# Reordering the hand-over from the output projection to the Strassen-style gate/up products: the slot of the last early weight tile, the order in which the rounded activation blocks are made, and step 0 on SP, PE, ACT and DVE

A Trainium2 kernel in raw Bass, reviewed for correctness before it was run.

## The reference

~~~python
import jax, jax.numpy as jnp
from jax import lax
import numpy as np
D_MODEL = 2048
BATCH = 1
SEQ = 512
DEPTH = 1
DEC_BATCH = 1
DEC_SEQ = 32
PAST_LEN = 256
CHUNK = 64
N_META = 16
MIX_WIDTH = D_MODEL
HEAD_DIM = 128
ATTN_WIDTH = MIX_WIDTH // 2
CONV_WIDTH = MIX_WIDTH - ATTN_WIDTH
N_HEADS = ATTN_WIDTH // HEAD_DIM
CONV_GROUP = 128
CONV_K = 3
D_FF = ((8 * D_MODEL // 3 + 255) // 256) * 256
IN_WIDTH = 3 * ATTN_WIDTH + 3 * CONV_WIDTH
SPLITS = [ATTN_WIDTH, 2 * ATTN_WIDTH, 3 * ATTN_WIDTH, 3 * ATTN_WIDTH + CONV_WIDTH, 3 * ATTN_WIDTH + 2 * CONV_WIDTH]
Q_BLOCK = 128
EPS = 1e-6
SB_SCALE = HEAD_DIM ** -0.5
kernel_name = "hymba_stickbreak_shortconv_stream_step"
def rms_norm(x, g):
    xf = x.astype(jnp.float32)
    y = xf * lax.rsqrt(jnp.mean(xf * xf, axis=-1, keepdims=True) + EPS)
    return (y * g.astype(jnp.float32)).astype(x.dtype)
def group_rms_norm(x, g, group):
    shp = x.shape
    n_grp = shp[-1] // group
    y = rms_norm(x.reshape(shp[:-1] + (n_grp, group)), g.reshape(n_grp, group))
    return y.reshape(shp)
def sb_attend(q, k, v, q_pos, k_pos):
    z = jnp.einsum('bqhd,bkhd->bhqk', q, k).astype(jnp.float32) * SB_SCALE
    visible = (k_pos[None, :] < q_pos[:, None])[None, None]
    log_1m_beta = jnp.where(visible, jax.nn.log_sigmoid(-z), 0.0)
    after = lax.cumsum(log_1m_beta, axis=3, reverse=True) - log_1m_beta
    w = jnp.where(visible, jnp.exp(jax.nn.log_sigmoid(z) + after), 0.0)
    return jnp.einsum('bhqk,bkhd->bqhd', w.astype(v.dtype), v)
def sb_attention_prompt(q, k, v):
    b, n, h, dh = q.shape
    n_blk = -(-n // Q_BLOCK)
    pad = n_blk * Q_BLOCK - n
    padw = ((0, 0), (0, pad), (0, 0), (0, 0))
    qp, kp, vp = jnp.pad(q, padw), jnp.pad(k, padw), jnp.pad(v, padw)
    pos = jnp.arange(n_blk * Q_BLOCK)
    q_blocks = qp.reshape(b, n_blk, Q_BLOCK, h, dh).transpose(1, 0, 2, 3, 4)
    pos_blocks = pos.reshape(n_blk, Q_BLOCK)
    out = lax.map(lambda a: sb_attend(a[0], kp, vp, a[1], pos), (q_blocks, pos_blocks))
    return out.transpose(1, 0, 2, 3, 4).reshape(b, n_blk * Q_BLOCK, h, dh)[:, :n]
def sb_attention_cached(q, k, v, k_cache, v_cache):
    p, t = k_cache.shape[1], q.shape[1]
    keys = jnp.concatenate([k_cache.astype(k.dtype), k], axis=1)
    vals = jnp.concatenate([v_cache.astype(v.dtype), v], axis=1)
    return sb_attend(q, keys, vals, p + jnp.arange(t), jnp.arange(p + t))
def short_conv(u, state, w):
    t = u.shape[1]
    ext = jnp.concatenate([state.astype(u.dtype), u], axis=1)
    y = sum(ext[:, i:i + t] * w[i].astype(u.dtype) for i in range(CONV_K))
    return y, ext[:, -(CONV_K - 1):]
def layer(h, attend, conv_state, w_in, w_out, conv_w, g_pre_mix, g_post_mix, g_attn_out,
          g_conv_out, g_pre_ffn, g_post_ffn, w_gate, w_up, w_down):
    b, t, _ = h.shape
    xn = rms_norm(h, g_pre_mix)
    proj = jnp.einsum('btd,de->bte', xn, w_in)
    q, k, v, gate_b, gate_c, conv_in = jnp.split(proj, SPLITS, axis=-1)
    q = q.reshape(b, t, N_HEADS, HEAD_DIM)
    k = k.reshape(b, t, N_HEADS, HEAD_DIM)
    v = v.reshape(b, t, N_HEADS, HEAD_DIM)
    attn = attend(q, k, v).reshape(b, t, ATTN_WIDTH)
    conv_y, conv_last = short_conv(gate_c * conv_in, conv_state, conv_w)
    mix = jnp.concatenate([group_rms_norm(attn, g_attn_out, HEAD_DIM),
                           group_rms_norm(gate_b * conv_y, g_conv_out, CONV_GROUP)], axis=-1)
    h = h + rms_norm(jnp.einsum('bte,ed->btd', mix, w_out), g_post_mix)
    xf = rms_norm(h, g_pre_ffn)
    ff = jax.nn.silu(jnp.einsum('btd,df->btf', xf, w_gate)) * jnp.einsum('btd,df->btf', xf, w_up)
    h = h + rms_norm(jnp.einsum('btf,fd->btd', ff, w_down), g_post_ffn)
    return h, k, v, conv_last
def setup_inputs(seed: int = 0) -> dict:
    key = jax.random.key(seed)
    ks = jax.random.split(key, 20)
    f32 = jnp.float32
    def nrm(k, shape, scale):
        return jax.random.normal(k, shape, f32) * scale
    def gain(k, shape):
        return 1.0 + 0.05 * jax.random.normal(k, shape, f32)
    return {
        "x_prompt": nrm(ks[0], (BATCH, SEQ, D_MODEL), 1.0),
        "x_sample": nrm(ks[1], (DEC_BATCH, DEC_SEQ, D_MODEL), 1.0),
        "cache_k": nrm(ks[2], (DEPTH, DEC_BATCH, PAST_LEN, N_HEADS, HEAD_DIM), 1.0),
        "cache_v": nrm(ks[3], (DEPTH, DEC_BATCH, PAST_LEN, N_HEADS, HEAD_DIM), 1.0),
        "state_conv": nrm(ks[4], (DEPTH, DEC_BATCH, CONV_K - 1, CONV_WIDTH), 1.0),
        "meta": nrm(ks[5], (N_META, D_MODEL), 1.0),
        "w_in": nrm(ks[6], (DEPTH, D_MODEL, IN_WIDTH), D_MODEL ** -0.5),
        "w_out": nrm(ks[7], (DEPTH, MIX_WIDTH, D_MODEL), MIX_WIDTH ** -0.5),
        "conv_w": nrm(ks[8], (DEPTH, CONV_K, CONV_WIDTH), CONV_K ** -0.5),
        "g_pre_mix": gain(ks[9], (DEPTH, D_MODEL)),
        "g_post_mix": gain(ks[10], (DEPTH, D_MODEL)),
        "g_attn_out": gain(ks[11], (DEPTH, ATTN_WIDTH)),
        "g_conv_out": gain(ks[12], (DEPTH, CONV_WIDTH)),
        "g_pre_ffn": gain(ks[13], (DEPTH, D_MODEL)),
        "g_post_ffn": gain(ks[14], (DEPTH, D_MODEL)),
        "w_gate": nrm(ks[15], (DEPTH, D_MODEL, D_FF), D_MODEL ** -0.5),
        "w_up": nrm(ks[16], (DEPTH, D_MODEL, D_FF), D_MODEL ** -0.5),
        "w_down": nrm(ks[17], (DEPTH, D_FF, D_MODEL), D_FF ** -0.5),
    }
def reference(x_prompt, x_sample, cache_k, cache_v, state_conv, meta, w_in, w_out, conv_w,
              g_pre_mix, g_post_mix, g_attn_out, g_conv_out, g_pre_ffn, g_post_ffn,
              w_gate, w_up, w_down):
    b = x_prompt.shape[0]
    hp = jnp.concatenate([jnp.broadcast_to(meta.astype(x_prompt.dtype)[None], (b, N_META, D_MODEL)),
                          x_prompt], axis=1)
    hs = x_sample
    zero_conv = jnp.zeros((b, CONV_K - 1, CONV_WIDTH), hp.dtype)
    kp_l, vp_l, cp_l, ks_l, vs_l, cs_l = [], [], [], [], [], []
    for l in range(DEPTH):
        params = (w_in[l], w_out[l], conv_w[l], g_pre_mix[l], g_post_mix[l], g_attn_out[l],
                  g_conv_out[l], g_pre_ffn[l], g_post_ffn[l], w_gate[l], w_up[l], w_down[l])
        hp, kp, vp, cp = layer(hp, sb_attention_prompt, zero_conv, *params)
        kc, vc = cache_k[l], cache_v[l]
        hs, ks_, vs_, cs_ = layer(hs, lambda q, k, v: sb_attention_cached(q, k, v, kc, vc),
                                  state_conv[l], *params)
        kp_l.append(kp); vp_l.append(vp); cp_l.append(cp)
        ks_l.append(ks_); vs_l.append(vs_); cs_l.append(cs_)
    y_prompt = hp[:, N_META:]
    y_sample = hs
    new_k_prompt = jnp.stack(kp_l)
    new_v_prompt = jnp.stack(vp_l)
    new_conv_prompt = jnp.stack(cp_l)
    new_k_sample = jnp.stack(ks_l)
    new_v_sample = jnp.stack(vs_l)
    new_conv_sample = jnp.stack(cs_l)
    return (y_prompt, y_sample, new_k_prompt, new_v_prompt, new_conv_prompt,
            new_k_sample, new_v_sample, new_conv_sample)
_drawn_inputs = setup_inputs
def setup_inputs(seed=0):
    import zlib
    import numpy as np
    out = dict(_drawn_inputs(seed))
    spreads = {}
    factors = {}
    for name, (base, spread) in spreads.items():
        noise = np.random.default_rng([zlib.crc32(name.encode()), seed]).standard_normal(out[name].shape)
        drawn = base * np.exp(spread * noise) if base else spread * noise
        out[name] = __import__('jax').numpy.asarray(drawn.astype(out[name].dtype))
    for name, factor in factors.items():
        out[name] = (out[name] * factor).astype(out[name].dtype)
    return out
~~~

## The kernel before

This version passed the check below.

Parts that the change does not touch are left out, as marked.

~~~python
from contextlib import ExitStack
import concourse.bass as bass
from concourse import mybir
F32 = mybir.dt.float32
F32R = mybir.dt.float32r
ALU = mybir.AluOpType
ACT = mybir.ActivationFunctionType
P = 128
EPS = 1e-6
def build_layer(nc, x_prompt, x_sample, cache_k, cache_v, state_conv, meta, w_in, w_out, conv_w,
                g_pre_mix, g_post_mix, g_attn_out, g_conv_out, g_pre_ffn, g_post_ffn,
                w_gate, w_up, w_down,
                y_prompt, y_sample, new_k_prompt, new_v_prompt, new_conv_prompt,
                new_k_sample, new_v_sample, new_conv_sample, h_scratch):
    D = x_prompt.shape[2]
    SEQ = x_prompt.shape[1]
    NMETA = meta.shape[0]
    TP = NMETA + SEQ
    TS = x_sample.shape[1]
    T = TP + TS
    HALF = T // 2
    LATE = slice(NMETA, T)
    LHALF = (T - NMETA) // 2
    KC = D // P
    HEADS = cache_k.shape[3]
    GROUPS = conv_w.shape[2] // P
    PAST = cache_k.shape[2]
    DFF = w_gate.shape[2]
    TAIL = TP % P
    MAIN = TP - TAIL
    QB = MAIN // P
    SCALE = float(P) ** -0.5
    assert ((T - NMETA) % 4, QB, TAIL, TS, PAST, HEADS, GROUPS) == (0, 4, 16, 32, 2 * P, 8, 8)
    TK = 8
    LEAD = 3
    SLOTS = 4
    PAIR_T = 12
    IN_T = PAIR_T * (HEADS + GROUPS) // 2
    OUT_T = 4 * KC + 6
    CH_OUT = IN_T // 2
    T_OUT = IN_T
    T_FF = IN_T + OUT_T
    KH = KC // 2
    TH = (T - NMETA) // 2
    TL = 2 * TH
    FF = DFF // P
    STEPS = FF
    RING_T = 4
    B11, B21, T2, T3, T1, T4, B22 = range(7)
    A11, A12, S2, S3, S1, A22, S4 = range(7)
    KBS = [4, 4, 4, 4, 3, 3]
    NQ = KC // 4
    DSTEPS = NQ * len(KBS)
    ALL = STEPS + DSTEPS
    XD = 12
    assert 2 * sum(KBS) == FF and KH == 8 and TL == T - NMETA and max(KBS) == 4
    BANK = 512
# ... lines 58 to 60 left out
    ZW = B3 + queries_of[3]
    BC = B1 + queries_of[1]
    BNN = BC + 2 * TS
    BTT = BNN + TS
# ... lines 65 to 67 left out
    C_STATE, C_CONVW = 0, 16
    C_PREMIX, C_POSTMIX = 40, 56
    C_ATTN, C_CONV = 72, 80
    C_PREFFN, C_POSTFFN = 88, 104
    NCOL = 120
    with ExitStack() as ctx:
        slab = ctx.enter_context(nc.sbuf_tensor("slab", [P, 212736 // 4], F32))
# ... lines 75 to 77 left out
        def sem(name):
            return ctx.enter_context(nc.semaphore(name))
# ... lines 80 to 85 left out
        RAW = 2 * TK * P
# ... lines 87 to 119 left out
        kc_tok = kc_tok_f.rearrange("p (j d) -> p j d", j=2)
        vc = vc_f.rearrange("p (j d) -> p j d", j=2)
        ulast = ulast_f.rearrange("p (a g) -> p a g", a=4)
        mx_hi, mx_lo = ([sb_at(f"mx_{part}{t}", 17408 * (2 * p + t), [P, KC, TH], F32R) for t in range(2)]
                        for p, part in enumerate(("hi", "lo")))
        XS_AT = {A11: 0, A12: 2, S2: 1, S3: 3, S1: 4, A22: 5, S4: 6}
        xs = [sb_at(f"xs{x}", 17408 * XS_AT[x], [P, 2, KH, TH], F32R) for x in range(7)]
        s2_raw = sb_at("s2_raw", 69632, [P, KH, TH])
        s1_raw = sb_at("s1_raw", 112640, [P, KH, TH])
        second_panel = sb_at("second_panel", 104448, [P, KH, 2 * P])
        panels = [sb_at("panel0", 121856, [P, KH, 2 * P]), sb_at("panel1", 173056, [P, KH, 2 * P]),
                  sb_at("panel2", 181248, [P, KH, 2 * P])]
        t2_raw = sb_at("t2_raw", 130048, [P, KH, P])
        m1, u2, m7 = ([sb_at(f"{name}_{odd}", (at, at_odd)[odd], [P, TH]) for odd in range(2)]
                      for name, at, at_odd in (("m1", 134144, 171264), ("u2", 135232, 209024), ("m7", 170176, 136320)))
        t_hi = sb_at("t_hi", 137408, [P, RING_T, KH * P], F32R)
        t_lo = sb_at("t_lo", 153792, [P, RING_T, KH * P], F32R)
        h2_sq = [sb_at(f"h2_sq{t}", (0, 52224)[t], [P, KC, TH]) for t in range(2)]
        gate = sb_at("gate", 189440, [P, 4, TH])
# ... lines 139 to 141 left out
        XD_AT = [0, 1, 4, 5, 2, 3, 6, 7, 8, 9, 10, 11]
        HID_OF = {A11: 1, A12: 2, S2: 5, S3: 0, S1: 4, A22: 3, S4: 6}
# ... lines 144 to 146 left out
        LASTC = KC - 4
# ... lines 148 to 154 left out
        ff_scr = [nc.dram_tensor(f"ff_{part}_scr", (P, 7, FF // 2, TH), F32, kind="Internal").ap()
# ... lines 156 to 162 left out
        RING = 8
# ... lines 164 to 169 left out
        ps = ctx.enter_context(nc.psum_tensor("ps", [P, 8, 512], F32))
# ... lines 171 to 304 left out
        UNITS = (QB + 1) * (KC // 4)
        def rows_of(j):
            return P if j < QB else TS
        def turn_no(u, is_y):
            before_h = max(0, u - 2) if not is_y else min(UNITS, u + 3)
            return u + before_h
        def turned_bank(u, is_y):
            return ps[:, 1 + turn_no(u, is_y) % 7, :]
        block = ctx.enter_context(nc.Block())
        WIDER = 8
        def out_tile(phase, k):
            return 4 * phase[1] + k if phase[0] == 4 else -1
        def raw_slot(phase, k):
            if out_tile(phase, k) == 4 * KC + 4:
                return t2_raw[:, :, :].rearrange("p k n -> p (k n)")
            if out_tile(phase, k) >= WIDER and k % 4 >= 2:
                return raw_more[:, (k % 2) * TK * P:(k % 2 + 1) * TK * P]
            return w_raw[:, (k % 2) * TK * P:(k % 2 + 1) * TK * P]
        def raw_loaded(phase, k):
            o = out_tile(phase, k)
            if o >= WIDER:
                in_place = (o - WIDER) // 4 + 1
                if k % 4 >= 2:
                    return out_loaded[k % 2], 16 * in_place
                return w_loaded[k % 2], 16 * (loads_of((4, WIDER // 4, T_OUT), k % 2 - 2) + in_place)
            return w_loaded[k % 2], 16 * loads_of(phase, k)
        def round_weights(phase, k):
# ... lines 332 to 338 left out
        def rest_of_weights(phase, k, engine=nc.vector):
            t = tile_no(phase, k)
            engine.wait_ge(hi_ready, t + 1)
            engine.tensor_tensor(w_lo[:, k % SLOTS, :], raw_slot(phase, k),
                                 w_hi[:, k % SLOTS, :].bitcast(F32), ALU.subtract).then_inc(lo_ready, 1)
        def multiply(slot, nk, width, col, x_hi, x_lo, x_at, out, ks, first, last):
            half = out.shape[2]
# ... lines 346 to 360 left out
        LAST = STEPS - 1
        first_pair = [sum(KBS[:b]) for b in range(len(KBS) + 1)]
        EARLY = 3
        PRE = 2 * EARLY
# ... lines 365 to 413 left out
        AW = HEADS * P
        h_scr = h_scratch
        @block.sync
        def _(sp):
# ... lines 418 to 421 left out
                sp.dma_start(x_tok[0][NMETA:P, f], xp[0:P - NMETA, f]).then_inc(x_loaded[0][h], 16)
                for j in range(1, QB):
                    sp.dma_start(x_tok[j][:, f], xp[j * P - NMETA:(j + 1) * P - NMETA, f])\
                      .then_inc(x_loaded[j][h], 16)
                sp.dma_start(x_tok[QB][0:TAIL, f], xp[SEQ - TAIL:SEQ, f]).then_inc(x_loaded[QB][h], 16)
                sp.dma_start(x_tok[QB][TAIL:TAIL + TS, f], x_sample[0][:, f]).then_inc(x_loaded[QB][h], 16)
            def load(phase, k, src):
                t = tile_no(phase, k)
                o = out_tile(phase, k)
                if o >= WIDER + 4:
                    sp.wait_ge(lo_ready, t - 3)
                elif o >= WIDER + 2:
                    sp.wait_ge(n1_ready, HEADS + GROUPS)
                elif not known(t) or t >= 2:
                    sp.wait_ge(lo_ready, t - 1)
                dst = raw_slot(phase, k).rearrange("p (k n) -> p k n", k=src.shape[-2])
                sp.dma_start(dst, src).then_inc(raw_loaded(phase, k)[0], 16)
            def load_pair(p, bases):
                phase = (PAIR_T, p, 0)
# ... lines 441 to 446 left out
            HEAD_COLS = (2 * AW, AW, 0)
            CONV_COLS = (3 * AW, 3 * AW + GROUPS * P, 3 * AW + 2 * GROUPS * P)
# ... lines 449 to 494 left out
            def load_panel(step, half):
                _, loaded, _ = panel_of(step, half)
                if step < STEPS:
                    src = gate_up[step % 2][:, KH * half:KH * (half + 1), step // 2 * 2 * P:(step // 2 + 1) * 2 * P]
                else:
                    b, m = (step - STEPS) // NQ, (step - STEPS) % NQ
                    src = w_down_v[:, half, first_pair[b]:first_pair[b + 1], 4 * P * m:4 * P * (m + 1)]
                sp.dma_start(panel_view(step, half), src).then_inc(loaded, 16)
            sp.wait_ge(lo_ready, T_FF - 2)
            load_panel(0, 0)
            sp.wait_ge(lo_ready, T_FF)
            load_panel(0, 1)
            def store_hidden(j):
                sp.wait_ge(hid_split, j + 1)
                for part, src in enumerate((hid_hi, hid_lo)):
                    sp.dma_start(ff_scr[part][:, :, j, :], src[:, :, :].bitcast(F32)).then_inc(hid_stored, 16)
            for step in range(1, ALL):
                if step == 1:
                    sp.wait_ge(tile_lo, ring(0, T1) + 1)
                elif step > 2:
                    sp.wait_ge(tile_lo, ring(step - 2, B22) + 1)
                load_panel(step, 0)
                if step == 1:
                    sp.wait_ge(xs_lo, 6)
                    sp.wait_ge(s_made, 4)
                else:
                    sp.wait_ge(tile_lo, ring(step - 1, T1) + 1)
                load_panel(step, 1)
                if step == LAST + 3:
                    store_hidden(FF // 2 - 1)
                if step > 3 and step % 2 == 0 and step // 2 - 2 < FF // 2 - 1:
                    store_hidden(step // 2 - 2)
                if step == ALL - NQ + 1:
# ... lines 528 to 537 left out
        def _(pe):
            acts = (act_hi, act_lo)
            halves_of_tile = (list(range(TK // 2)), list(range(TK // 2, TK)))
            def chunk(phase, k, no, points, late=False):
# ... lines 542 to 544 left out
                for half in range(2):
                    pe.wait_ge(lo_ready, tile_no(phase, k + half) + 1)
                    for part in range(2):
                        mm = multiply((k + half) % SLOTS, TK, P, 0, *acts, TK * half, out,
# ... lines 549 to 556 left out
            for c in range(KC + 3):
# ... lines 558 to 572 left out
                if c >= 3:
                    k = c - 3
                    if k % TK == 0:
                        pe.wait_ge(lo_ready, k // TK + 1)
                    pe.wait_ge(x_ready, k + 1)
                    mm = multiply(k // TK, TK, P, 0, act_hi, act_lo, k // TK * TK, acc[0], [k % TK],
# ... lines 579 to 583 left out
            def input_sums():
                pe.wait_ge(diag_ready, 1)
                for j in range(QB + 1):
                    n = P if j < QB else TAIL + TS
                    mm = nc.tensor.matmul((bank_a, bank_b)[j // 4][:, j % 4 * P:j % 4 * P + n], neg1[0:n, :],
                                          buf_e[0:n, j * P:j * P + n], start=j % 4 == 0, stop=True,
                                          skip_group_check=True)
                mm.then_inc(ms_ready, 1)
            def row_sums(added_up, made, total, square):
                pe.wait_ge(added_up, KC - 1)
                for part, x in enumerate((total, square)):
                    if part:
                        pe.wait_ge(made, KC)
                    for h, bank in enumerate((bank_a, bank_b)):
                        mm = nc.tensor.matmul(bank[:, 0:LHALF], neg1[:, :], x[:, h * LHALF:(h + 1) * LHALF],
                                              start=part == 0, stop=part == 1)
                mm.then_inc(ms_ready, 1)
            def into(out, w, x, start=False):
                return nc.tensor.matmul(out, w, x, start=start, stop=True, skip_group_check=True)
# ... lines 603 to 766 left out
            def out_sums(t):
                for part, (x, added_up) in enumerate(((buf_g[:, tokens_of(t)], (sq_added, (KC - 1) * (t + 1))),
# ... lines 769 to 771 left out
                    mm = nc.tensor.matmul(ps[:, 4 + 2 * t, 0:TH], neg1[:, :], x, start=part == 0, stop=part == 1)
                mm.then_inc(ms_ready, 1)
            pe.wait_ge(chunk_copied, CH_OUT)
            lag = 2
            for c in range(KC + lag):
                for e, k in ((0, c), (1, c - lag)):
                    if not 0 <= k < KC:
                        continue
                    if k % TK == 0:
                        pe.wait_ge(lo_ready, T_OUT + 2 * e + k // TK + 1)
                    if e == 0:
                        pe.wait_ge(*mix_chunk(c))
# ... lines 784 to 786 left out
            for e in range(2, 2 * KC):
# ... lines 788 to 791 left out
                for half in range(2):
                    pe.wait_ge(lo_ready, T_OUT + 2 * e + half + 1)
                    out_part(e, half, list(range(TK)))
                if e == KC:
                    out_sums(0)
                if e == KC + 9:
                    pe.wait_ge(h2_summed, 4)
                    nc.tensor.matmul(ps[:, 5, 0:TH], neg1[:, :], h2_sq[0][:, 0, :], start=True, stop=True)\
                        .then_inc(ms_ready, 1)
            out_sums(1)
            def pre_product(k):
                step, q = k // 2, k % 2
                pe.wait_ge(lo_ready, T_OUT + 4 * KC + k + 1)
                pe.wait_ge(xs_lo, 3 if q else 2)
                pe.wait_ge(out_copied, 2 * KC)
                hi, lo = (w[:, k % SLOTS, :].rearrange("p (k n) -> p k n", k=TK) for w in (w_hi, w_lo))
# ... lines 808 to 813 left out
            def h2_sums(g):
# ... lines 815 to 817 left out
                if g == 3:
                    mm.then_inc(ms_ready, 1)
            def keep_busy(n, bank):
                for _ in range(n):
                    nc.tensor.matmul(ps[:, bank, 0:TH], neg1_r[:, :], xs[A11][:, 0, 0, :], start=True, stop=True,
# ... lines 823 to 830 left out
            for g in range(2):
                h2_sums(g)
            pre_product(3)
            for g in range(2, 4):
                h2_sums(g)
            pre_product(4)
            pe.wait_ge(ms_log, 5)
            pre_product(5)
            pe.wait_ge(rstd_ready, 5)
            keep_busy(48, 2)
            for ready, n in (((s_made, 1), 18), ((s_made, 2), 16), ((xs_lo, 4), 16), ((s_made, 3), 15)):
                pe.wait_ge(*ready)
                keep_busy(n, 2)
            def product(out, i, x, begins, ends):
                hi, lo = tile_of(t_hi, i), tile_of(t_lo, i)
                for k in range(KH):
                    for w, part in ((hi, 0), (hi, 1), (lo, 0)):
                        mm = nc.tensor.matmul(out, w[:, k, :], xs[x][:, part, k, :],
                                              start=begins and k == 0 and w is hi and part == 0,
                                              stop=k == KH - 1 and w is lo, skip_group_check=True)
                mm.then_inc(product_done, 1)
            xs_needed = {A11: 1, A12: 3, S2: 5, S3: 6, S1: 7, A22: 4, S4: 8}
            for step in range(STEPS):
                j = step // 2
                for q in range(7):
                    if step < EARLY and q <= B21:
                        continue
                    i = ring(step, q)
                    pe.wait_ge(tile_lo, i + 1)
                    if step == 0:
                        pe.wait_ge(xs_lo, xs_needed[q])
                    if q == B11 and step >= 2:
                        pe.wait_ge(*((silu_made, 4 * j), (c12_up, j))[step % 2])
# ... lines 864 to 871 left out
                    if q == T4:
                        pe.wait_ge(m7_copied, step + 1)
                    if q == B22:
                        pe.wait_ge(c22_made, step + 1)
                    product(step_bank(step, "acababa"[q]), i, q, q in (B11, B21, T3), True)
            for d in range(DSTEPS):
                b, m = d // NQ, d % NQ
                for q in range(7):
# ... lines 880 to 884 left out
                    if d == 0:
                        if q == B11:
                            pe.wait_ge(silu_made, 4 * (STEPS // 2))
                        if q == B21:
                            pe.wait_ge(c21_made, STEPS - 1)
                        if q == T3:
                            pe.wait_ge(c12_up, STEPS // 2)
                            pe.wait_ge(c11_made, STEPS)
                    if d == 1 and q == B11:
                        pe.wait_ge(c21_made, STEPS)
                    in_y = {B11: 7 * (d - 1), B21: 7 * (d - 1) + 2, T2: 7 * d + 1, T3: 7 * (d - 1) + 6,
                            T1: 7 * d + 3, T4: 7 * d + 4, B22: 7 * d + 5}[q]
# ... lines 897 to 937 left out
            pe.wait_ge(last_added, 3)
            token_sums(y_sq_last[:, 3, :], ends=True).then_inc(ms_ready, 1)
            keep_busy_last(6)
            pe.wait_ge(y_added, 7 * DSTEPS)
# ... lines 942 to 946 left out
        def _(act):
            A = nc.scalar.activation
# ... lines 949 to 957 left out
            def store_head(prompt, sample, i, src, done):
# ... lines 959 to 962 left out
                act.dma_start(sample[bass.ds(i, 1), :, :].rearrange("h p d -> p (h d)"),
                              src[0:TS, QB + 1, :]).then_inc(done, 16)
            def make_rstd(r):
                act.wait_ge(ms_ready, r + 1)
                if r:
                    out = rstd[:, tokens_of((r - 1) // 2)]
# ... lines 969 to 1004 left out
            def weights_of(a):
# ... lines 1006 to 1008 left out
                last.then_inc(w_made, 1)
            def square_mix(src, n, ready):
                act.wait_ge(*ready)
                if not known(n) or n > 0:
                    act.wait_ge(mixed, n)
                A(buf_e[:, LATE], src[:, LATE], ACT.Square).then_inc(sq_ready, 1)
                act.wait_ge(sq_ready, n + 1)
                A(sq_hi, buf_e[:, NMETA:TP], ACT.Copy).then_inc(sq_hi_ready, 1)
            def square_row(src, out, made, added_up, c):
                if not known(c) or c > 1:
                    act.wait_ge(added_up, c - 1)
                if len(src.shape) == 3:
                    out = out.rearrange("p (h t) -> p h t", h=2)
                A(out, src, ACT.Square).then_inc(made, 1)
            for at_col, rows in ((C_STATE, state_conv[0, 0]), (C_CONVW, conv_w[0]),
                                 (C_PREMIX, g_pre_mix), (C_POSTMIX, g_post_mix),
# ... lines 1025 to 1166 left out
            act.dma_start(new_conv_sample[0, 0].rearrange("a (g p) -> (a g) p", p=P),
                          rows[2 * GROUPS:4 * GROUPS, :]).then_inc(conv_stored, 16)
            def x_block(c0, n, t):
                return resid[:, c0:c0 + n, tokens_of(t)]
            def x_high(x, src, *ready, k=0, n=KH):
                act.wait_ge(*ready)
                nc.scalar.copy(xs[x][:, 0, k:k + n, :], src).then_inc(xs_hi, 1)
            def square_stream(t, g):
# ... lines 1175 to 1206 left out
            for ahead in range(4 * KC + LEAD - 2, 4 * KC + SLOTS):
                round_weights((4, ahead // 4, T_OUT), ahead % 4)
            def tile_high(i):
                step, q = step_of(i)
                if i >= RING_T:
                    act.wait_ge(product_done, i - RING_T + PRE + 1)
                if q in (B11, B21):
                    act.wait_ge(*panel_of(step, q)[1:])
                elif q != B22:
                    act.wait_ge(t_made, 4 * step + {T1: 1, T2: 2, T3: 3, T4: 4}[q])
                nc.scalar.copy(tile_of(t_hi, i), raw_tile(i)).then_inc(tile_hi, 1)
            make_rstd(3)
            for g in range(4):
                if g < PRE - SLOTS:
                    round_weights((4, KC, T_OUT), SLOTS + g)
                square_stream(1, g)
            load_log_table(2)
            for q in (T2, T3, T1):
                tile_high(ring(0, q))
            make_rstd(4)
            act.wait_ge(product_done, PRE)
            x_high(A22, x_block(KH, KH, 1), x_normed, 8)
            x_high(S2, s2_raw[:, :, :], s_made, 2)
            def silu(block, ready):
                act.wait_ge(*ready)
                A(block, block, ACT.Silu).then_inc(silu_made, 1)
            def finish_gate(step, j):
                silu(quarter(gate, 1, 0), (c21_made, step + 1))
                act.wait_ge(product_done, products_by(step, B22))
                A(quarter(gate, 0, 1), step_bank(step, "a"), ACT.Silu).then_inc(silu_made, 1)
            def copy_out(out, step, q, letter, made):
                act.wait_ge(product_done, products_by(step, q))
                if step >= 2:
                    if step % 2:
                        act.wait_ge(hid_made, step // 2)
                    else:
                        act.wait_ge({B11: c11_made, T2: c21_made, T3: c22_made}[q], step - 1)
                A(out[step % 2][:, :], step_bank(step, letter), ACT.Copy).then_inc(made, 1)
            def round_hidden(j):
                act.wait_ge(hid_summed, 4 * (j + 1))
# ... lines 1247 to 1256 left out
            def load_hidden_after(step, q):
# ... lines 1258 to 1262 left out
                for i in first:
                    act.wait_ge(product_done, 7 * LAST + i // 2 + 1)
                    load_hidden(i)
                d = step - STEPS
                if d >= 0 and d % NQ == NQ - 1 and 0 <= q < 7:
                    i = d // NQ * 7 + q + XD
                    if i < 7 * len(KBS):
                        act.wait_ge(product_done, 7 * step + q + 1)
                        load_hidden(i)
            for step in range(STEPS):
                is_gate, j = step % 2 == 0, step // 2
                if not is_gate:
                    finish_gate(step - 1, j)
                if step:
                    tile_high(ring(step, T3))
                if step == 0:
                    x_high(S3, x_block(0, KH, 1), s_made, 3)
                copy_out(m1, step, B11, "a", m1_copied)
                if step:
                    tile_high(ring(step, T1))
                if step == 0:
                    x_high(S1, s1_raw[:, :, :], s_made, 4)
                load_hidden_after(step, 0)
                tile_high(ring(step, T4))
                load_hidden_after(step, 1)
                if not is_gate and j:
                    round_hidden(j - 1)
                copy_out(u2, step, T2, "a", u2_copied)
                tile_high(ring(step, B22))
                load_hidden_after(step, 2)
                if step == 0:
                    act.wait_ge(tile_lo, ring(0, B22) + 1)
                    act.wait_ge(xs_lo, 7)
                    x_high(S4, x_block(KH, KH, 0), s_made, 4)
                copy_out(m7, step, T3, "b", m7_copied)
                if step + 1 >= EARLY:
                    tile_high(ring(step + 1, B11))
                load_hidden_after(step, 3)
                if step + 1 >= EARLY:
                    tile_high(ring(step + 1, B21))
                if is_gate:
                    silu(quarter(gate, 0, 0), (c11_made, step + 1))
                    silu(quarter(gate, 1, 1), (c22_made, step + 1))
                tile_high(ring(step + 1, T2))
            def scale_chunk(c):
                A(y_of(c), y_of(c), ACT.Copy, scale=cols[:, C_POSTFFN + c:C_POSTFFN + c + 1]).then_inc(y_scaled, 1)
            def square_chunks(d, n):
                for c in (4 * (d % NQ) + 2 * n, 4 * (d % NQ) + 2 * n + 1):
                    act.wait_ge(y_added, 7 * d + 6 + n)
                    square_row(y_of(c), y_sq[c % 2][:, :], y_squared, y_sq_added, c)
                    act.wait_ge(y_squared, c + 1)
                    scale_chunk(c)
            for d in range(DSTEPS):
                for q in range(3, 10):
                    if STEPS + d + q // 7 < ALL:
                        tile_high(ring(STEPS + d, q))
                    if d == 0 and q == 8:
                        round_hidden(FF // 2 - 1)
# ... lines 1321 to 1346 left out
            copy_h(0)
            act.wait_ge(ms_ready, 6)
            A(rstd_tok, ps[:, 0, 0:QB + 1], ACT.Ln, scale=-1.0 / D, bias=eps[:, 0:1]).then_inc(ms_log, 1)
            act.wait_ge(ms_log, 6)
# ... lines 1351 to 1354 left out
        def _(dve):
            V = nc.vector
# ... lines 1357 to 1437 left out
            for c in range(KC):
# ... lines 1439 to 1442 left out
                V.scalar_tensor_tensor(out=act_lo[:, c, :], in0=h_ring[:, s, :], scalar=column(C_PREMIX + c),
                                       in1=act_hi[:, c, :].bitcast(F32), op0=ALU.mult,
                                       op1=ALU.subtract).then_inc(x_ready, 1)
            dve.wait_ge(lo_ready, LEAD)
            for j in range(RING):
                dve.wait_ge(h_stored[j], 16 * (KC // RING))
# ... lines 1449 to 1587 left out
            def normalize(t, c0, n):
                for c in range(c0, c0 + n):
                    x = resid[:, c, tokens_of(t)]
                    last = V.scalar_tensor_tensor(out=x, in0=x, scalar=column(c + C_PREFFN), in1=rstd[:, tokens_of(t)],
                                                  op0=ALU.mult, op1=ALU.mult)
                last.then_inc(x_normed, 1)
            def x_rest(x, made, block, k=0, n=KH):
                dve.wait_ge(xs_hi, made)
                V.tensor_tensor(xs[x][:, 1, k:k + n, :], block, xs[x][:, 0, k:k + n, :].bitcast(F32), ALU.subtract)\
                    .then_inc(xs_lo, 1)
            def x_block(c0, t, k=0, n=KH):
                return resid[:, c0 + k:c0 + k + n, tokens_of(t)]
            for e in range(2 * KC):
# ... lines 1601 to 1635 left out
            for ahead in range(4 * KC + LEAD - 2, 4 * KC + SLOTS):
                rest_of_weights((4, ahead // 4, T_OUT), ahead % 4)
            def tile_rest(i):
                dve.wait_ge(tile_hi, i + 1)
                V.tensor_tensor(tile_of(t_lo, i), raw_tile(i), tile_of(t_hi, i).bitcast(F32), ALU.subtract)\
                    .then_inc(tile_lo, 1)
            def combine(step, q):
                b11, b12 = (block_of_weights(step, 0, n) for n in range(2))
                b21, b22 = (block_of_weights(step, 1, n) for n in range(2))
# ... lines 1645 to 1654 left out
            a11, a21 = (x_block(0, t) for t in range(2))
            a12, a22 = (x_block(KH, t) for t in range(2))
            for g in range(-1, 4):
                if g + 1 < 4:
                    scale_mix(1, g + 1)
                if g >= 0:
                    add_mix(1, g)
                    if g < PRE - SLOTS:
                        rest_of_weights((4, KC, T_OUT), SLOTS + g)
            combine(0, T1)
            combine(0, T2)
            combine(0, T3)
            combine(0, T4)
            for q in (T2, T3, T1):
                tile_rest(ring(0, q))
            dve.wait_ge(rstd_ready, 5)
            dve.wait_ge(h2_stored, 16 * 8)
            for c in range(0, KC, 4):
                normalize(1, c, 4)
            dve.wait_ge(x_normed, 8)
            V.tensor_tensor(s1_raw[:, :, :], a21, a22, ALU.add).then_inc(s_made, 1)
            dve.wait_ge(product_done, PRE)
            dve.wait_ge(s_made, 1)
            V.tensor_tensor(s2_raw[:, :, :], s1_raw[:, :, :], a11, ALU.subtract).then_inc(s_made, 1)
            x_rest(A22, 4, a22)
            V.tensor_tensor(a21, a11, a21, ALU.subtract).then_inc(s_made, 1)
            x_rest(S2, 5, s2_raw[:, :, :])
            V.tensor_tensor(a12, a12, s2_raw[:, :, :], ALU.subtract).then_inc(s_made, 1)
            def sum_of(step, up, t, n):
                return up[1][:, :] if step % 2 else quarter(gate, t, n)
            def c11(step):
                dve.wait_ge(product_done, products_by(step, B21))
                dve.wait_ge(m1_copied, step + 1)
                if step >= 2 and step % 2 == 0:
                    dve.wait_ge(hid_made, step // 2)
                V.tensor_tensor(sum_of(step, m1, 0, 0), step_bank(step, "c"), m1[step % 2][:, :], ALU.add)\
                    .then_inc(c11_made, 1)
            def c22(step):
                dve.wait_ge(product_done, products_by(step, T1))
                dve.wait_ge(m7_copied, step + 1)
                V.tensor_tensor(sum_of(step, m7, 1, 1), step_bank(step, "a"), m7[step % 2][:, :], ALU.add)\
                    .then_inc(c22_made, 1)
            def c21(step):
                dve.wait_ge(product_done, products_by(step, T4))
                dve.wait_ge(u2_copied, step + 1)
                V.tensor_tensor(sum_of(step, u2, 1, 0), step_bank(step, "b"), u2[step % 2][:, :], ALU.add)\
                    .then_inc(c21_made, 1)
            def times_gate(step):
                dve.wait_ge(product_done, products_by(step, B22))
                dve.wait_ge(silu_made, 4 * (step // 2 + 1))
                if 1 < step < LAST:
# ... lines 1706 to 1722 left out
                V.tensor_tensor(d21, d11, d21, ALU.subtract).then_inc(hid_summed, 1)
            def more_hidden_sums(j):
                V.tensor_tensor(s2, s1, d11, ALU.subtract).then_inc(hid_summed, 1)
                dve.wait_ge(hid_summed, 4 * j + 3)
                V.tensor_tensor(s4, d12, s2, ALU.subtract).then_inc(hid_summed, 1)
            def hidden_rest(j):
                dve.wait_ge(hid_rounded, j + 1)
                V.tensor_tensor(hid_lo[:, :, :], hid[:, :, :], hid_hi[:, :, :].bitcast(F32), ALU.subtract)\
                    .then_inc(hid_split, 1)
            for step in range(STEPS):
                after_up = step % 2 == 0 and step > 0
                if step:
                    tile_rest(ring(step, T3))
                    combine(step, T4)
                if after_up:
                    times_gate(step - 1)
                if step == 0:
                    x_rest(S3, 6, a21)
                if step % 2 and step > 1:
                    hidden_sums(step // 2 - 1)
                if step:
                    tile_rest(ring(step, T1))
                if step % 2 and step > 1:
                    more_hidden_sums(step // 2 - 1)
                if step == 0:
                    x_rest(S1, 7, s1_raw[:, :, :])
                if after_up:
                    times_gate_rest(step - 1)
                tile_rest(ring(step, T4))
                if step:
                    c11(step)
                if step % 2 and step > 1:
                    hidden_rest(step // 2 - 1)
                tile_rest(ring(step, B22))
                if step == 0:
                    x_rest(S4, 8, a12)
                    dve.wait_ge(xs_lo, 8)
                    c11(step)
                if step + 1 >= EARLY:
                    tile_rest(ring(step + 1, B11))
                combine(step + 1, T1)
                c22(step)
                combine(step + 1, T2)
                if step + 1 >= EARLY:
                    tile_rest(ring(step + 1, B21))
                c21(step)
                combine(step + 1, T3)
                tile_rest(ring(step + 1, T2))
            def take_down(d, q):
                t, n, before = {B11: (0, 0, None), B21: (0, 0, B11), T2: (1, 0, None), T3: (1, 1, None),
                                T1: (1, 1, T3), T4: (1, 0, T2), B22: (0, 1, None)}[q]
                c = 4 * (d % NQ) + 2 * n
                y = y_parts[c // KH][:, c % KH:c % KH + 2, t * TH:(t + 1) * TH]
                dve.wait_ge(product_done, 7 * (STEPS + d) + q + 1)
                if d == KH // 4 and q == B11:
                    dve.wait_ge(hid_stored, 32 * (FF // 2))
# ... lines 1779 to 1831 left out
            for u in range(UNITS):
# ... lines 1833 to 1836 left out
                V.scalar_tensor_tensor(out=y_tok[0:n, j, f], in0=turned_bank(u, 1)[0:n, :], scalar=rstd_tok[0:n, j:j + 1],
                                       in1=y_tok[0:n, j, f], op0=ALU.mult, op1=ALU.add).then_inc(y_made, 1)
        def add_square(pool, total, square, made, added_up, c):
            pool.wait_ge(made, c + 1)
            if c == 0:
                ins = nc.gpsimd.tensor_copy(total, square)
# ... lines 1843 to 1847 left out
        def _(pool):
            G = nc.gpsimd
# ... lines 1850 to 1857 left out
            for k in range(1, LEAD):
                pool.wait_ge(lo_ready, k)
                rest_of_weights((PAIR_T, 0, 0), k, nc.gpsimd)
            def mask(buf, made, ready, heads):
                pool.wait_ge(x_squared, 2 * (QB + 1))
                pool.wait_ge(made, heads)
                for at_z, n, first in ((0, P, NMETA), (B1, P, 0), (B3, P, 0), (B2, P, 0), (BTT, TAIL, 0),
                                       (BNN, TS, 0)):
                    x = buf[0:n, at_z:at_z + n]
                    last = G.affine_select(out=x, in_=x, compare_op=ALU.is_gt, fill=0.0, base=first,
                                           pattern=[[1, n]], channel_multiplier=-1)
                last.then_inc(ready, 1)
            for heads in range(1, HEADS + 1):
                mask(relu, sp_made, sp_ready, heads)
# ... lines 1872 to 1888 left out
_INS = ["x_prompt", "x_sample", "cache_k", "cache_v", "state_conv", "meta", "w_in", "w_out", "conv_w",
        "g_pre_mix", "g_post_mix", "g_attn_out", "g_conv_out", "g_pre_ffn", "g_post_ffn",
        "w_gate", "w_up", "w_down"]
def kernel(**inputs):
# ... lines 1893 to 1898 left out
    args = [nc.dram_tensor(n, a.shape, _mybir.dt.from_np(a.dtype), kind="ExternalInput").ap()
# ... lines 1900 to 1907 left out
    for i, shape in enumerate(outs):
        args.append(nc.dram_tensor(f"out_{i}_dram", shape, _mybir.dt.float32, kind="ExternalOutput").ap())
    args.append(nc.dram_tensor("h_scratch", (128, d // 128, tp + ts), _mybir.dt.float32, kind="Internal").ap())
# ... lines 1911 to 1914 left out
~~~

## The change

The change shortens the stretch between the last out-projection product and the first full feed-forward step. The last pre-product weight tile gets its own raw slot, so the second weight panel can be fetched without waiting for that tile to be split. The activation sums S1 to S4 are computed back to back, and their high/low splits follow in the order S2, S3, S1, A22, S4 in which PE consumes them. DVE's step 0 is peeled out of the loop, and the PE filler matmuls are resized to the new gaps.

~~~diff
--- before.py
+++ after.py
@@ -125,8 +125,9 @@
         XS_AT = {A11: 0, A12: 2, S2: 1, S3: 3, S1: 4, A22: 5, S4: 6}
         xs = [sb_at(f"xs{x}", 17408 * XS_AT[x], [P, 2, KH, TH], F32R) for x in range(7)]
         s2_raw = sb_at("s2_raw", 69632, [P, KH, TH])
         s1_raw = sb_at("s1_raw", 112640, [P, KH, TH])
+        last_early = sb_at("last_early", 112640, [P, TK * P])
         second_panel = sb_at("second_panel", 104448, [P, KH, 2 * P])
         panels = [sb_at("panel0", 121856, [P, KH, 2 * P]), sb_at("panel1", 173056, [P, KH, 2 * P]),
                   sb_at("panel2", 181248, [P, KH, 2 * P])]
         t2_raw = sb_at("t2_raw", 130048, [P, KH, P])
@@ -314,8 +315,10 @@
         WIDER = 8
         def out_tile(phase, k):
             return 4 * phase[1] + k if phase[0] == 4 else -1
         def raw_slot(phase, k):
+            if out_tile(phase, k) == 4 * KC + 5:
+                return last_early[:, :]
             if out_tile(phase, k) == 4 * KC + 4:
                 return t2_raw[:, :, :].rearrange("p k n -> p (k n)")
             if out_tile(phase, k) >= WIDER and k % 4 >= 2:
                 return raw_more[:, (k % 2) * TK * P:(k % 2 + 1) * TK * P]
@@ -427,9 +430,11 @@
                 sp.dma_start(x_tok[QB][TAIL:TAIL + TS, f], x_sample[0][:, f]).then_inc(x_loaded[QB][h], 16)
             def load(phase, k, src):
                 t = tile_no(phase, k)
                 o = out_tile(phase, k)
-                if o >= WIDER + 4:
+                if o == 4 * KC + 5:
+                    sp.wait_ge(ms_ready, 4)
+                elif o >= WIDER + 4:
                     sp.wait_ge(lo_ready, t - 3)
                 elif o >= WIDER + 2:
                     sp.wait_ge(n1_ready, HEADS + GROUPS)
                 elif not known(t) or t >= 2:
@@ -501,9 +506,8 @@
                     src = w_down_v[:, half, first_pair[b]:first_pair[b + 1], 4 * P * m:4 * P * (m + 1)]
                 sp.dma_start(panel_view(step, half), src).then_inc(loaded, 16)
             sp.wait_ge(lo_ready, T_FF - 2)
             load_panel(0, 0)
-            sp.wait_ge(lo_ready, T_FF)
             load_panel(0, 1)
             def store_hidden(j):
                 sp.wait_ge(hid_split, j + 1)
                 for part, src in enumerate((hid_hi, hid_lo)):
@@ -514,9 +518,9 @@
                 elif step > 2:
                     sp.wait_ge(tile_lo, ring(step - 2, B22) + 1)
                 load_panel(step, 0)
                 if step == 1:
-                    sp.wait_ge(xs_lo, 6)
+                    sp.wait_ge(xs_lo, 5)
                     sp.wait_ge(s_made, 4)
                 else:
                     sp.wait_ge(tile_lo, ring(step - 1, T1) + 1)
                 load_panel(step, 1)
@@ -836,11 +840,11 @@
             pre_product(4)
             pe.wait_ge(ms_log, 5)
             pre_product(5)
             pe.wait_ge(rstd_ready, 5)
-            keep_busy(48, 2)
-            for ready, n in (((s_made, 1), 18), ((s_made, 2), 16), ((xs_lo, 4), 16), ((s_made, 3), 15)):
-                pe.wait_ge(*ready)
+            keep_busy(62, 2)
+            for made, n in ((1, 18), (2, 18), (3, 18), (4, 16)):
+                pe.wait_ge(s_made, made)
                 keep_busy(n, 2)
             def product(out, i, x, begins, ends):
                 hi, lo = tile_of(t_hi, i), tile_of(t_lo, i)
                 for k in range(KH):
@@ -848,9 +852,9 @@
                         mm = nc.tensor.matmul(out, w[:, k, :], xs[x][:, part, k, :],
                                               start=begins and k == 0 and w is hi and part == 0,
                                               stop=k == KH - 1 and w is lo, skip_group_check=True)
                 mm.then_inc(product_done, 1)
-            xs_needed = {A11: 1, A12: 3, S2: 5, S3: 6, S1: 7, A22: 4, S4: 8}
+            xs_needed = {A11: 1, A12: 3, S2: 4, S3: 5, S1: 6, A22: 7, S4: 8}
             for step in range(STEPS):
                 j = step // 2
                 for q in range(7):
                     if step < EARLY and q <= B21:
@@ -1220,13 +1224,12 @@
                 if g < PRE - SLOTS:
                     round_weights((4, KC, T_OUT), SLOTS + g)
                 square_stream(1, g)
             load_log_table(2)
+            make_rstd(4)
             for q in (T2, T3, T1):
                 tile_high(ring(0, q))
-            make_rstd(4)
             act.wait_ge(product_done, PRE)
-            x_high(A22, x_block(KH, KH, 1), x_normed, 8)
             x_high(S2, s2_raw[:, :, :], s_made, 2)
             def silu(block, ready):
                 act.wait_ge(*ready)
                 A(block, block, ACT.Silu).then_inc(silu_made, 1)
@@ -1270,41 +1273,46 @@
                         act.wait_ge(product_done, 7 * step + q + 1)
                         load_hidden(i)
             for step in range(STEPS):
                 is_gate, j = step % 2 == 0, step // 2
-                if not is_gate:
+                if not is_gate and step > 1:
                     finish_gate(step - 1, j)
                 if step:
                     tile_high(ring(step, T3))
-                if step == 0:
-                    x_high(S3, x_block(0, KH, 1), s_made, 3)
+                if step == 1:
+                    finish_gate(0, 0)
                 copy_out(m1, step, B11, "a", m1_copied)
                 if step:
                     tile_high(ring(step, T1))
                 if step == 0:
-                    x_high(S1, s1_raw[:, :, :], s_made, 4)
+                    x_high(S3, x_block(0, KH, 1), s_made, 3)
+                    x_high(A22, x_block(KH, KH, 1), x_normed, 8)
+                    act.wait_ge(s_made, 4)
+                    x_high(S1, s1_raw[:, :, :], xs_lo, 4)
                 load_hidden_after(step, 0)
                 tile_high(ring(step, T4))
                 load_hidden_after(step, 1)
                 if not is_gate and j:
                     round_hidden(j - 1)
                 copy_out(u2, step, T2, "a", u2_copied)
                 tile_high(ring(step, B22))
                 load_hidden_after(step, 2)
+                copy_out(m7, step, T3, "b", m7_copied)
                 if step == 0:
                     act.wait_ge(tile_lo, ring(0, B22) + 1)
-                    act.wait_ge(xs_lo, 7)
+                    act.wait_ge(xs_lo, 6)
                     x_high(S4, x_block(KH, KH, 0), s_made, 4)
-                copy_out(m7, step, T3, "b", m7_copied)
+                    tile_high(ring(1, T2))
                 if step + 1 >= EARLY:
                     tile_high(ring(step + 1, B11))
                 load_hidden_after(step, 3)
                 if step + 1 >= EARLY:
                     tile_high(ring(step + 1, B21))
                 if is_gate:
                     silu(quarter(gate, 0, 0), (c11_made, step + 1))
                     silu(quarter(gate, 1, 1), (c22_made, step + 1))
-                tile_high(ring(step + 1, T2))
+                if step:
+                    tile_high(ring(step + 1, T2))
             def scale_chunk(c):
                 A(y_of(c), y_of(c), ACT.Copy, scale=cols[:, C_POSTFFN + c:C_POSTFFN + c + 1]).then_inc(y_scaled, 1)
             def square_chunks(d, n):
                 for c in (4 * (d % NQ) + 2 * n, 4 * (d % NQ) + 2 * n + 1):
@@ -1664,10 +1672,8 @@
             combine(0, T1)
             combine(0, T2)
             combine(0, T3)
             combine(0, T4)
-            for q in (T2, T3, T1):
-                tile_rest(ring(0, q))
             dve.wait_ge(rstd_ready, 5)
             dve.wait_ge(h2_stored, 16 * 8)
             for c in range(0, KC, 4):
                 normalize(1, c, 4)
@@ -1675,12 +1681,16 @@
             V.tensor_tensor(s1_raw[:, :, :], a21, a22, ALU.add).then_inc(s_made, 1)
             dve.wait_ge(product_done, PRE)
             dve.wait_ge(s_made, 1)
             V.tensor_tensor(s2_raw[:, :, :], s1_raw[:, :, :], a11, ALU.subtract).then_inc(s_made, 1)
-            x_rest(A22, 4, a22)
             V.tensor_tensor(a21, a11, a21, ALU.subtract).then_inc(s_made, 1)
-            x_rest(S2, 5, s2_raw[:, :, :])
+            dve.wait_ge(s_made, 2)
             V.tensor_tensor(a12, a12, s2_raw[:, :, :], ALU.subtract).then_inc(s_made, 1)
+            tile_rest(ring(0, T2))
+            x_rest(S2, 4, s2_raw[:, :, :])
+            tile_rest(ring(0, T3))
+            x_rest(S3, 5, a21)
+            tile_rest(ring(0, T1))
             def sum_of(step, up, t, n):
                 return up[1][:, :] if step % 2 else quarter(gate, t, n)
             def c11(step):
                 dve.wait_ge(product_done, products_by(step, B21))
@@ -1728,37 +1738,39 @@
             def hidden_rest(j):
                 dve.wait_ge(hid_rounded, j + 1)
                 V.tensor_tensor(hid_lo[:, :, :], hid[:, :, :], hid_hi[:, :, :].bitcast(F32), ALU.subtract)\
                     .then_inc(hid_split, 1)
-            for step in range(STEPS):
-                after_up = step % 2 == 0 and step > 0
-                if step:
-                    tile_rest(ring(step, T3))
-                    combine(step, T4)
+            x_rest(S1, 7, s1_raw[:, :, :])
+            tile_rest(ring(0, T4))
+            tile_rest(ring(0, B22))
+            x_rest(A22, 6, a22)
+            x_rest(S4, 8, a12)
+            dve.wait_ge(xs_lo, 8)
+            c22(0)
+            combine(1, T1)
+            combine(1, T2)
+            c11(0)
+            combine(1, T3)
+            tile_rest(ring(1, T2))
+            c21(0)
+            for step in range(1, STEPS):
+                after_up = step % 2 == 0
+                tile_rest(ring(step, T3))
+                combine(step, T4)
                 if after_up:
                     times_gate(step - 1)
-                if step == 0:
-                    x_rest(S3, 6, a21)
                 if step % 2 and step > 1:
                     hidden_sums(step // 2 - 1)
-                if step:
-                    tile_rest(ring(step, T1))
+                tile_rest(ring(step, T1))
                 if step % 2 and step > 1:
                     more_hidden_sums(step // 2 - 1)
-                if step == 0:
-                    x_rest(S1, 7, s1_raw[:, :, :])
                 if after_up:
                     times_gate_rest(step - 1)
                 tile_rest(ring(step, T4))
-                if step:
-                    c11(step)
+                c11(step)
                 if step % 2 and step > 1:
                     hidden_rest(step // 2 - 1)
                 tile_rest(ring(step, B22))
-                if step == 0:
-                    x_rest(S4, 8, a12)
-                    dve.wait_ge(xs_lo, 8)
-                    c11(step)
                 if step + 1 >= EARLY:
                     tile_rest(ring(step + 1, B11))
                 combine(step + 1, T1)
                 c22(step)
~~~

## The check

The check is the build for the chip, then a run in the instruction-level simulator with its race detector on. The run must end, and the outputs must be finite and agree with the reference within bounds. The ways it can end:

A. it passes
B. a data race: two accesses to the same memory (SBUF, PSUM or DRAM) that nothing orders, a PSUM bank conflict among them
C. a semaphore race: a wait that different increments can meet, or an increment or clear that is not ordered with a wait and can change what the wait sees
D. deadlock or hang: instructions wait on each other for ever, whether the build finds the cycle, the simulator stops, or the run times out
E. NaN or inf turns up in an output or on the way
F. wrong values: finite, but they differ from the reference by more than the check allows
G. a read of memory that was never written or still holds another tile's data, or an access out of bounds
H. the build refuses the kernel: no space, an operand or instruction that the hardware rules do not allow, or a check of the builder such as low-precision accumulation
I. the chip stops the program with an error

## The review, before the run

**xs_hi / xs_lo counts.** Three splits precede this code.
- ACT now makes S2 (4), S3 (5), A22 (6), S1 (7), S4 (8). The calls `x_rest(S2, 4..)`, `(S3, 5..)`, `(S1, 7..)`, `(A22, 6..)`, `(S4, 8..)` match.
- `xs_lo` runs S2 4, S3 5, S1 6, A22 7, S4 8. This equals the new `xs_needed`.

**Overlays.** One xs tile is 17408 bytes.
- xs[S1] (69632..87040) covers `s2_raw`. ACT waits `s_made` 4 and `xs_lo` 4 first, so both DVE reads of `s2_raw` are finished.
- xs[S4] (104448..121856) covers `second_panel` and `s1_raw`. ACT waits `tile_lo` for B22 and `xs_lo` 6, which is now the S1 split. Safe.
- xs[S1] and xs[A22] appear to cover the old weight slots. ACT and DVE both wait `product_done` PRE first.
- The new `dve.wait_ge(s_made, 2)` covers the read of `s2_raw` in the a12 update.

**Panel (1,1) at `xs_lo` 5.** A22 is not split yet at that point. panel1 and panel2 span 173056..189440, or 16384 bytes. The block slices and neighbouring addresses suggest `resid` starts near 173056 with 2240 bytes per chunk. The panels would then cover chunks 0..7 only, which are a11 and a21. Those are finished at S3 plus `s_made` 4. `gate` would reach chunks 8 and 9, and its first write still follows `xs_lo` 8.

**Step 0 deadlock trace.**
- T2 needs `tile_lo` 1, `xs_lo` 4 and m1.
- T3 needs `xs_lo` 5.
- T1 needs `xs_lo` 6 and u2.
- T4 needs `xs_lo` 7 and m7.
- B22 needs `xs_lo` 8 and `c22_made` 1.

ACT's `copy_out(m7, 0)` needs only T3. ACT's `tile_high(ring(1, T2))` needs `t_made` 6 and T3. DVE reaches `combine(1, T2)` after `c22(0)`, which needs T1 and m7. `c21(0)` needs T4, which no longer waits on DVE. SP's panel (1,0) needs `tile_lo` 3, then (1,1) needs `xs_lo` 5. No cycle. `tile_hi` and `tile_lo` still rise in ring order.

**make_rstd(4) earlier.** `ms_ready` 5 comes from `h2_sums(3)`, ahead of `pre_product(4)`. PE needs `ms_log` 5 only before `pre_product(5)`. No cycle.

**PSUM.** `c22(0)` reads bank a after T1, and B22 waits `c22_made`. `copy_out(m7)` reads bank b, and T4 waits `m7_copied`. Filler stays on bank 2.

**second_panel without `lo_ready` T_FF.** Tile 69 no longer uses `w_raw`, and tile 68 is in `t2_raw`. T_FF-2 covers tiles 64 to 67. `last_early` ends at 116736 and starts at 112640, exactly where `second_panel` ends.

**last_early contents.** ACT's read is ordered by `hi_ready`. DVE's read is ordered by its own stream and `x_normed` 8 before `s1_raw` is written. The previous occupant is not shown. If it is the square/sum rows, `ms_ready` 4 (`out_sums(1)`) retires them.

**Least trusted: tile 69's load.**
- It still increments `w_loaded[1]`, the semaphore of tile 65. The targets are 15 and 16 in-place loads.
- The old wait `lo_ready, t - 3` proved that tile 65 had been consumed. The new branch waits only on `ms_ready` 4.
- Tile 68's wait proves only tile 64. ACT rounds 65 after its e loop, while `ms_ready` 4 needs only work from that loop.
- So no visible edge puts tile 65's wait before tile 69's increment. The Trainium skill's DMA page warns about two in-flight DMAs sharing one semaphore.
- In time the gap looks safe. Tile 65 is issued once tile 61 is split, long before. ACT reaches its wait right after its last out-projection work, before the final sums and a new DMA can complete. A strict semaphore checker could still object.

Numerics: the same sums and splits, only reordered.

Chances: A 0.51, B 0.10, C 0.30, D 0.04, E 0.01, F 0.02, G 0.01, H 0.01, I 0.00.

Forecast: A.

## The result

The version failed with a semaphore race.

~~~text
SemaphoreRace: SP (I-532) increments semaphore 142:w_loaded1 from 1072 to 1088 and is not ordered after Activation (I-21803)'s wait for it >= 1072, which can be met by SP (I-524) (incremented it to 1072) and also by this update: on hardware the wait may pass after either.
~~~

## The repair

A later version passed the same check. Against the failing version:

~~~diff
--- before.py
+++ after.py
@@ -426,18 +426,19 @@
                 for j in range(1, QB):
                     sp.dma_start(x_tok[j][:, f], xp[j * P - NMETA:(j + 1) * P - NMETA, f])\
                       .then_inc(x_loaded[j][h], 16)
                 sp.dma_start(x_tok[QB][0:TAIL, f], xp[SEQ - TAIL:SEQ, f]).then_inc(x_loaded[QB][h], 16)
                 sp.dma_start(x_tok[QB][TAIL:TAIL + TS, f], x_sample[0][:, f]).then_inc(x_loaded[QB][h], 16)
             def load(phase, k, src):
                 t = tile_no(phase, k)
                 o = out_tile(phase, k)
                 if o == 4 * KC + 5:
+                    sp.wait_ge(lo_ready, t - 3)
                     sp.wait_ge(ms_ready, 4)
                 elif o >= WIDER + 4:
                     sp.wait_ge(lo_ready, t - 3)
                 elif o >= WIDER + 2:
                     sp.wait_ge(n1_ready, HEADS + GROUPS)
                 elif not known(t) or t >= 2:
                     sp.wait_ge(lo_ready, t - 1)
                 dst = raw_slot(phase, k).rearrange("p (k n) -> p k n", k=src.shape[-2])
                 sp.dma_start(dst, src).then_inc(raw_loaded(phase, k)[0], 16)
~~~

## Why

**The lines.** `raw_slot` now gives the tile with `o == 4 * KC + 5` its own buffer, `last_early`. `load` gives that tile its own wait:

`if o == 4 * KC + 5: sp.wait_ge(ms_ready, 4)`

`raw_loaded` was left alone, so the tile still counts on `w_loaded[k % 2]`, a semaphore shared with earlier tiles.

**Which tiles.** KC is 16, so this is out tile 69, called with k = 5.
- For o = 69, `in_place = (69 - 8) // 4 + 1` = 16.
- For o = 65, it is 15. Both have k % 4 = 1, so both use `w_loaded[1]`, one step of 16 apart.
- The message's 1072 is 16 × 67 and 1088 is 16 × 68. That leaves 52 from `loads_of`, whose body is left out. It fits half of the 96 IN_T tiles plus half of the first 8 out tiles.

So I-524 is the load of tile 65, I-532 is the load of tile 69, and I-21803 is ACT's wait for tile 65.

**What SP knows when it issues tile 69.** T_OUT is 96, so tile 69 has t = 165.
- Tile 68's own wait, `lo_ready, t - 3`, is 161. It proves that tiles up to out tile 64 are split.
- By the counts shown, `ms_ready` 4 is raised by `out_sums(1)`. On PE it stands after the e loop, whose last `lo_ready` wait shown is `T_OUT + 2 * e + half + 1` = 96 + 64. That proves tiles up to 63.
- ACT rounds tiles 65, 66 and 67 in `range(4 * KC + LEAD - 2, 4 * KC + SLOTS)`, after its own e loop.

Neither SP wait requires that range to have started. ACT may still be before its wait for 1072 when tile 69 begins to increment. The wait can then be met by I-524 or with the help of I-532, as the message says.

**How the change opened it.** Before, tile 69 took the branch `o >= WIDER + 4` and waited `lo_ready` 162. That wait did two jobs. It freed the `w_raw` slot, and it proved that tile 65's wait on the shared semaphore had passed. With a private buffer the first job vanished, and the replacement wait does not do the second.

**The repair.** It adds `sp.wait_ge(lo_ready, t - 3)` ahead of the `ms_ready` wait in the new branch.
- 162 means that tile number 161, out tile 65, has been split.
- The split waits `hi_ready, t + 1`, which ACT raises on rounding the tile, after its wait for 1072 (the body of `round_weights` is left out).
- So the wait on I-524 precedes I-532 by a chain of semaphores.

This cures the ordering; it does not hide it. The repair leaves everything else untouched: the new order of S1 to S4, `xs_needed`, the peeled step 0, the panel waits and the PE filler. Since that version passed, none of these causes this failure.

**Not settled.** What `last_early` held before is not printed, so the need for `ms_ready` 4 beside the new wait is not shown. The new wait alone, or a separate semaphore for tile 69, was not run.

## On a chip

It could do harm: the Trainium skill's page on DMA bandwidth and descriptors says that two DMAs in flight on one semaphore can let a wait pass before the first has fully landed, so ACT could round a partly stale tile 65. That needs both loads in flight together, and tile 65 is issued well before tile 69, so a chip may seldom or never show it. No chip run is shown.

## The review in hindsight

The review named the cause and chose another letter. It found that tile 69 "still increments `w_loaded[1]`, the semaphore of tile 65", with targets one load apart. It also saw that the replaced wait had proved tile 65 consumed, and that "no visible edge puts tile 65's wait before tile 69's increment". That is the tool's message almost word for word.

The step that went wrong is "In time the gap looks safe." The check includes a race detector, and what counts is an ordering chain, not a likely schedule. The review had already shown that the visible chain was missing, then let a guess about timing outweigh it, with 0.30 for C against 0.51 for A.

The timing argument also rested on a new DMA not being able to "complete". A DMA's semaphore rises before completion: on the SP queue the unused share of the 16 arrives at once and the rest engine by engine.

The printed code was enough. `out_sums(1)` is reached after `lo_ready` 160, tile 68 waits for 161, and tile 65's split is 162. No wait in SP's path to tile 69 shown in the code reached 162.

## What to carry to other kernels

When a DMA moves to a private buffer, check whether the wait being replaced also kept order on a shared completion semaphore. Before each increment of such a semaphore by a DMA that may be in flight together with an earlier one, name every wait on the earlier one's value and the chain that puts it first; issue order on one queue and a comfortable gap in time are not that chain. Either keep the old consumption wait beside the new one, as the repair did, or follow the DMA page's advice of one semaphore per in-flight slot, and make the same check again wherever that slot is reused.
